# A change to a kernel

A Trainium2 kernel in raw Bass. Each change is traced through the code before it is run; then its result is given, and at the end why.

## The inputs

From the reference program:

~~~python
D_MODEL = 1024
BATCH = 1
SEQ = 256
DEPTH = 2
CHUNK = 64
N_META = 16
Q_BLOCK = 128
N_MIXERS = 2
MLA_HEADS = 16
MLA_Q_RANK = 384
MLA_KV_RANK = 256
MLA_NOPE = 64
MLA_ROPE = 32
MLA_V = 64
MLA_QK = MLA_NOPE + MLA_ROPE
ROPE_THETA = 10000.0
GLA_HEADS = 4
GLA_DK = D_MODEL // 2 // GLA_HEADS
GLA_DV = D_MODEL // GLA_HEADS
GLA_GATE_RANK = 16
GLA_TAU = 16.0
N_GROUPS = 4
EXPERTS_PER_GROUP = 8
N_EXPERTS = N_GROUPS * EXPERTS_PER_GROUP
TOP_K = 2
D_EXPERT = 256
EPS = 1e-6
N_MLA_LAYERS = (DEPTH + 1) // 2
N_GLA_LAYERS = DEPTH // 2
MLA_IN = MLA_Q_RANK + MLA_KV_RANK + MLA_ROPE
GLA_NK = GLA_HEADS * GLA_DK
GLA_NV = GLA_HEADS * GLA_DV
GLA_IN = 2 * GLA_NK + GLA_NV + GLA_GATE_RANK + GLA_NV
kernel_name = "hybrid_mla_gla_hmoe_streaming"
_drawn_inputs = setup_inputs
def setup_inputs(seed: int = 0) -> dict:
    key = jax.random.key(seed)
    ks = iter(jax.random.split(key, 40))
    f32 = jnp.float32
    def dense(shape, fan_in):
        return jax.random.normal(next(ks), shape, f32) * (fan_in ** -0.5)
    def gain(shape):
        return 1.0 + 0.01 * jax.random.normal(next(ks), shape, f32)
    def bias(shape, s):
        return s * jax.random.normal(next(ks), shape, f32)
    nm, ng = N_MLA_LAYERS, N_GLA_LAYERS
    return {
        "x": jax.random.normal(next(ks), (BATCH, SEQ, D_MODEL), f32),
        "meta_tokens": jax.random.normal(next(ks), (N_META, D_MODEL), f32),
        "norm_mix": gain((DEPTH, D_MODEL)),
        "norm_ffn": gain((DEPTH, D_MODEL)),
        "mla_w_in": dense((nm, D_MODEL, MLA_IN), D_MODEL),
        "mla_g_q": gain((nm, MLA_Q_RANK)),
        "mla_w_uq": dense((nm, MLA_Q_RANK, MLA_HEADS * MLA_QK), MLA_Q_RANK),
        "mla_g_kv": gain((nm, MLA_KV_RANK)),
        "mla_w_ukv": dense((nm, MLA_KV_RANK, MLA_HEADS * (MLA_NOPE + MLA_V)), MLA_KV_RANK),
        "mla_g_qn": gain((nm, MLA_QK)),
        "mla_g_kn": gain((nm, MLA_QK)),
        "mla_w_o": dense((nm, MLA_HEADS * MLA_V, D_MODEL), MLA_HEADS * MLA_V),
        "gla_w_in": dense((ng, D_MODEL, GLA_IN), D_MODEL),
        "gla_w_gate_up": dense((ng, GLA_GATE_RANK, GLA_NK), GLA_GATE_RANK),
        "gla_b_gate": bias((ng, GLA_NK), 0.1),
        "gla_g_out": gain((ng, GLA_DV)),
        "gla_w_o": dense((ng, GLA_NV, D_MODEL), GLA_NV),
        "moe_w_rg": dense((DEPTH, D_MODEL, N_GROUPS), D_MODEL),
        "moe_b_rg": bias((DEPTH, N_GROUPS), 0.01),
        "moe_w_re": dense((DEPTH, D_MODEL, N_EXPERTS), D_MODEL),
        "moe_b_re": bias((DEPTH, N_EXPERTS), 0.01),
        "moe_w_gate": dense((DEPTH, N_EXPERTS, D_MODEL, D_EXPERT), D_MODEL),
        "moe_w_up": dense((DEPTH, N_EXPERTS, D_MODEL, D_EXPERT), D_MODEL),
        "moe_w_down": dense((DEPTH, N_EXPERTS, D_EXPERT, D_MODEL), D_EXPERT),
    }
def setup_inputs(seed=0):
    import zlib
    import numpy as np
    out = dict(_drawn_inputs(seed))
    spreads = {}
    factors = {'mla_g_q': 5.239,
     'mla_g_kn': 3.108,
     'gla_g_out': 81.321,
     'moe_b_re': 3.875,
     'moe_b_rg': 2.756}
    for name, (base, spread) in spreads.items():
        noise = np.random.default_rng([zlib.crc32(name.encode()), seed]).standard_normal(out[name].shape)
        drawn = base * np.exp(spread * noise) if base else spread * noise
        out[name] = __import__('jax').numpy.asarray(drawn.astype(out[name].dtype))
    for name, factor in factors.items():
        out[name] = (out[name] * factor).astype(out[name].dtype)
    return out
~~~

## The kernel

This version passes the check below. Parts that the changes do not touch are left out, as marked.

~~~python
from contextlib import ExitStack
import numpy as np
import concourse.bass as bass
from concourse import mybir
F32 = mybir.dt.float32
I32 = mybir.dt.int32
ALU = mybir.AluOpType
ACT = mybir.ActivationFunctionType
AX = mybir.AxisListType
P = 128
D = 1024
KD = D // P
SEQ, META = 256, 16
POS = META + SEQ
CHUNK = 64
COL = [META, META + P, 0]
WID = [P, P, META]
EPS = 1e-6
HEADS, NOPE, ROPE, VD = 16, 64, 32, 64
QK = NOPE + ROPE
QR, KVR = 384, 256
ZA, ZB = QR, KVR + ROPE
MASK_ROWS = 2
BIG = 1e30
GH, GDK, GDV, GRANK, TAU = 4, 128, 256, 16, 16.0
SUB = 32
NSUB = SEQ // SUB
NG, EPG, NE, FE = 4, 8, 32, 256
SLOTS = 32
GE = 4
GROUPS = NE // GE
OFF = 1000.0
COMBINE = [0, 1, 7, 3, 4, 2]
LOOP_LINKS = 4
ROUNDS = -(-POS // SLOTS) - 1
def constants():
    parts, at, w = [], {}, 0
    def put(name, a):
        nonlocal w
        full = np.zeros((P, a.shape[1]), np.float32)
        full[:a.shape[0]] = a
        parts.append(full)
        at[name] = (w, w + a.shape[1])
        w += a.shape[1]
# ... lines 45 to 48 left out
    put("slot", np.tile(np.arange(SLOTS) - OFF, (P, 1)))
    put("first", np.tile(np.arange(NE, 0, -1), (P, 1)))
# ... lines 51 to 69 left out
    def __init__(self, eng, sem):
        self.eng, self.sem, self.n, self.base = eng, sem, 0, 0
    def __call__(self, ins):
        self.n += 1
        ins.then_inc(self.sem, 1)
        self.eng.wait_ge(self.sem, self.base + self.n)
def program(nc, a, out):
    with ExitStack() as ctx:
        build(nc, a, out, ctx)
def build(nc, a, out, ctx):
    def sb(name, shape, dt=F32):
        return ctx.enter_context(nc.sbuf_tensor(name, shape, dt))
    def sem(name):
        return ctx.enter_context(nc.semaphore(name))
    _, _, at = constants()
    CW = max(e for _, e in at.values())
    cst = sb("cst", [P, CW])
    def c(name):
        return cst[:, at[name][0]:at[name][1]]
    ident, before, ones = c("ident"), c("before"), c("ones")
# ... lines 90 to 92 left out
    PART = 8192
    ring = sb("ring", [P, 3 * PART])
    RA, RB, RD = (ring[:, i * PART:(i + 1) * PART] for i in range(3))
# ... lines 96 to 106 left out
    ARENA = 17300
    arena = sb("arena", [P, ARENA])
    top = [0]
    def take(*shape):
        n = int(np.prod(shape))
        assert top[0] + n <= ARENA, (top[0], n)
        v = arena[:, top[0]:top[0] + n]
        top[0] += n
        if len(shape) == 2:
            v = v.rearrange("p (a b) -> p a b", a=shape[0])
        if len(shape) == 3:
            v = v.rearrange("p (a b c) -> p a b c", a=shape[0], b=shape[1])
        return v
    L = take(3, NG + NE)
    E5 = take(3, NG + 1)
    le, eq, s1, s2, sel = (take(3, NE) for _ in range(5))
    rm, gates = take(3, NE + GE), take(3, NE + GE)
    mg, m1, m2, pm, w1, w2 = (take(3) for _ in range(6))
    g4 = take(3, NG)
# ... lines 126 to 131 left out
    GT = take(POS)
# ... lines 133 to 150 left out
    PR = COL[1] + POS + META
# ... lines 152 to 164 left out
    gk = [take(GH, POS) for _ in range(3)]
    glr = take(POS)
    gos, gor = take(2, GH), take(2, GH)
    attM = take(GH, SEQ)
    gla_end = top[0]
    gtq = gt[:, :, 0:SEQ]
    gsq = xflat[:, 2 * GH * POS:2 * GH * POS + GDV]
    att = xflat[:, 0:2 * GH * POS].rearrange("p (t g s) -> p t g s", t=2, g=GH)
    attT = [w.rearrange("p a b -> p (a b)")[:, o:o + 3 * P] for w in (ga, gt) for o in (0, 3 * P)]
    gyT = hT[:, :, 0:SEQ]
    print("ends", moe_end, mla_end, att_end, gla_end)
    ps = ctx.enter_context(nc.psum_tensor("ps", [P, 8, 512], F32))
    names = """in_h in_c in_small in_moe in_rows w_z w_q w_kv w_mo w_gqk w_gv w_gr w_go
        w_a w_b w_d a_read b_read d_read
        act_link dve_link dve_loop zeroed consts
        rstd_ok xn_act xn_dve xn_turned hT_ok
        z_done z_rstd z_kr z_scaled c_turned cT_ok tabs_ok
        q_done kv_done q_copied q_squared v_copied k_squared q_sums k_sums k_rstd k_scaled qk_ready
        qk_turned qT_ok kT_ok
        s_done s_shift p_exp p_scaled p_turned pt_act pt_dve pv_done o_copied mo_done mo_add
        g_job g_act g_dve g_abs g_log gq_dif gq_exp gq_ok gk_dif gk_exp gk_ok g_att g_attm g_rexp
        g_attT g_aT_act g_aT_dve g_o g_orstd g_y g_yT g_yTc go_done go_add
        lg_done lg_copied lg_turned e_dif e_exp sel_ok rank_done
        m_sg m_xg m_xe m_gT m_gTc m_exp m_hid m_hT m_hTc m_ya m_yd m_c m_add stored"""
    S = {n: sem(n) for n in names.split()}
    (in_h, in_c, in_small, in_moe, in_rows, w_z, w_q, w_kv, w_mo, w_gqk, w_gv, w_gr, w_go,
     w_a, w_b, w_d, a_read, b_read, d_read,
     act_link, dve_link, dve_loop, zeroed, consts,
     rstd_ok, xn_act, xn_dve, xn_turned, hT_ok,
     z_done, z_rstd, z_kr, z_scaled, c_turned, cT_ok, tabs_ok,
     q_done, kv_done, q_copied, q_squared, v_copied, k_squared, q_sums, k_sums, k_rstd, k_scaled, qk_ready,
     qk_turned, qT_ok, kT_ok,
     s_done, s_shift, p_exp, p_scaled, p_turned, pt_act, pt_dve, pv_done, o_copied, mo_done, mo_add,
     g_job, g_act, g_dve, g_abs, g_log, gq_dif, gq_exp, gq_ok, gk_dif, gk_exp, gk_ok, g_att, g_attm, g_rexp,
     g_attT, g_aT_act, g_aT_dve, g_o, g_orstd, g_y, g_yT, g_yTc, go_done, go_add,
     lg_done, lg_copied, lg_turned, e_dif, e_exp, sel_ok, rank_done,
     m_sg, m_xg, m_xe, m_gT, m_gTc, m_exp, m_hid, m_hT, m_hTc, m_ya, m_yd, m_c, m_add, stored) = S.values()
    def rep(ap, n):
        return ap.unsqueeze(2).to_broadcast([ap.shape[0], ap.shape[1], n])
    def rep3(ap, n):
        return ap.unsqueeze(3).to_broadcast([*ap.shape, n])
    def over(ap, n):
        return ap.unsqueeze(1).to_broadcast([ap.shape[0], n, ap.shape[1]])
    def flat(ap):
        return ap.rearrange("p a b -> p (a b)")
    NT = [3, 2]
    ADDS = [0, 2 * NT[0] * GROUPS, 2 * (NT[0] + NT[1]) * GROUPS]
    NORM_TILES = [3, 3, 3, 2]
    NB = [sum(NORM_TILES[:i]) for i in range(5)]
    H_DONE = [(in_h, 48), (mo_add, 6), (m_add, ADDS[1]), (go_add, 4)]
    N_SMALL, N_ROWS = 11, 2 * MASK_ROWS
    wz = ring[:, 0:KD * (ZA + ZB)].rearrange("p (k n) -> p k n", k=KD)
    o_q = KD * (ZA + ZB)
    wq = ring[:, o_q:o_q + 3 * HEADS * QK].rearrange("p (k n) -> p k n", k=3)
    o_kv = o_q + 3 * HEADS * QK
    wkv = ring[:, o_kv:o_kv + 2 * HEADS * (NOPE + VD)].rearrange("p (k n) -> p k n", k=2)
    o_sq = o_kv + 2 * HEADS * (NOPE + VD)
    sq = ring[:, o_sq:o_sq + HEADS * QK].rearrange("p (h f) -> p h f", h=HEADS)
    wmo, wqk, wv, wrr, wgo = (r.rearrange("p (k n) -> p k n", k=KD) for r in (RD, RA, RB, RD, RA))
    HK = KD // 2
    moeA, moeB = (r.rearrange("p (m e n) -> p m e n", m=2, e=GE) for r in (RA, RB))
    moeD = RD.rearrange("p (e n) -> p e n", e=GE)
    VO = 2 * GH * GDK
    LRO = VO + GH * GDV
    RO = LRO + GRANK
    JOBS = [("lr", 0, "act", 0)] + [("q", n, "act", 1 + n) for n in range(GH)]
    JOBS += [("a", n, "dve", (5 + n) % 8) for n in range(GH)] + [("k", n, "act", 1 + n) for n in range(GH)]
    JOBS += [("v", n, "act", (5 + n) % 8) for n in range(6)] + [("r", n, "dve", 4 + n) for n in range(4)]
    counts = {"act": 0, "dve": 0}
    emptied = []
    for _, _, who, _ in JOBS:
        counts[who] += 1
        emptied.append(({"act": g_act, "dve": g_dve}[who], counts[who]))
    before_me = [max((i for i in range(j) if JOBS[i][3] == JOBS[j][3]), default=None) for j in range(len(JOBS))]
    K_END, V_END, R_END = 13, 19, 23
    block = ctx.enter_context(nc.Block())
    @block.sync
    def _(sp):
        sp.dma_start(h[:, 0, :], a["x"][0, 0:P, :]).then_inc(in_h, 16)
        sp.dma_start(h[:, 1, :], a["x"][0, P:SEQ, :]).then_inc(in_h, 16)
        sp.wait_ge(zeroed, 1)
        sp.dma_start(h[0:META, 2, :], a["meta_tokens"]).then_inc(in_h, 16)
        sp.dma_start(cst[:, :], a["const"]).then_inc(in_c, 16)
        with nc.allow_non_contiguous_dma(reason="gains, a column per block"):
            for n in range(4):
                src = a["norm_mix" if n % 2 == 0 else "norm_ffn"][n // 2]
                sp.dma_start(gn[:, n, :], src.rearrange("(p k) -> p k", k=KD)).then_inc(in_small, 16)
            sp.dma_start(gc5[:, 0:3], a["mla_g_q"][0].rearrange("(p k) -> p k", k=3)).then_inc(in_small, 16)
            sp.dma_start(gc5[:, 3:5], a["mla_g_kv"][0].rearrange("(p k) -> p k", k=2)).then_inc(in_small, 16)
            sp.dma_start(gcol[0:NOPE, 0:1], a["mla_g_qn"][0, 0:NOPE].rearrange("(p o) -> p o", o=1)).then_inc(in_small, 16)
            sp.dma_start(gcol[0:NOPE, 1:2], a["mla_g_kn"][0, 0:NOPE].rearrange("(p o) -> p o", o=1)).then_inc(in_small, 16)
            sp.dma_start(bg[:, :], a["gla_b_gate"][0].rearrange("(g p) -> p g", p=P)).then_inc(in_small, 16)
        sp.dma_start(gqk[:, 0, :], a["mla_g_qn"].to_broadcast([P, QK])).then_inc(in_small, 16)
# ... lines 258 to 272 left out
        sp.dma_start(wgu[0:GRANK, :], a["gla_w_gate_up"][0]).then_inc(in_moe, 16)
        sp.dma_start(gout[:, :], a["gla_g_out"].to_broadcast([P, GDV])).then_inc(in_moe, 16)
        def experts(l, g, gate):
            for p, dst, read, lo, landed in ((0, moeA, a_read, 0, w_a), (1, moeB, b_read, HK, w_b)):
                for s, v in gate[p] if gate else [(read, g + GROUPS * l)]:
                    sp.wait_ge(s, v)
                for m, name in ((0, "moe_w_gate"), (1, "moe_w_up")):
                    src = a[name][l].rearrange("(g e) (p k) n -> g p e (k n)", e=GE, k=KD)
                    sp.dma_start(dst[:, m], src[bass.ds(g, 1), :, :, lo * FE:(lo + HK) * FE]
                                 .rearrange("g p e n -> (g p) e n")).then_inc(landed, 16)
            for s, v in gate[2] if gate else [(d_read, g + GROUPS * l)]:
                sp.wait_ge(s, v)
            src = a["moe_w_down"][l].rearrange("(g e) (p k) n -> g p e (k n)", e=GE, k=2)
            sp.dma_start(moeD, src[bass.ds(g, 1)].rearrange("g p e n -> (g p) e n")).then_inc(w_d, 16)
        def all_experts(l, gate):
            experts(l, 0, gate)
            with sp.Fori(1, GROUPS) as g:
                experts(l, g, None)
        all_experts(0, [[(q_done, 3)], [(kv_done, 3), (k_sums, 3)], [(mo_done, 6)]])
        gw_in = a["gla_w_in"][0].rearrange("(p k) n -> p k n", k=KD)
        sp.wait_ge(a_read, GROUPS)
        sp.dma_start(wqk, gw_in[:, :, 0:VO]).then_inc(w_gqk, 16)
        sp.wait_ge(b_read, GROUPS)
        sp.dma_start(wv, gw_in[:, :, VO:LRO]).then_inc(w_gv, 16)
        sp.wait_ge(d_read, GROUPS)
        sp.dma_start(wrr, gw_in[:, :, RO:RO + D]).then_inc(w_gr, 16)
        sp.wait_ge(g_job, K_END)
        sp.dma_start(wgo, a["gla_w_o"][0].rearrange("(k p) n -> p k n", p=P)).then_inc(w_go, 16)
        all_experts(1, [[(go_done, 4)], [(g_job, V_END)], [(g_job, R_END)]])
        for i in range(2):
            sp.wait_ge(m_add, ADDS[2] - 2 + 2 * i)
            sp.dma_start(out[0, i * P:(i + 1) * P, :], h[:, i, :]).then_inc(stored, 16)
        sp.wait_ge(stored, 32)
    @block.gpsimd
    def _(pool):
        pool.memset(h[:, 2, :], 0.0).then_inc(zeroed, 1)
        pool.memset(eps_b, EPS).then_inc(consts, 1)
        pool.memset(epsqk_b, QK * EPS).then_inc(consts, 1)
        pool.memset(one_b, 1.0).then_inc(consts, 1)
        pool.memset(vt[:, 2, :, :], 0.0).then_inc(zeroed, 1)
        pool.memset(gprod, 1.0).then_inc(zeroed, 1)
        pool.memset(scl, 0.0).then_inc(zeroed, 1)
        for i in range(2):
            pool.memset(mx[i], 0.0).then_inc(zeroed, 1)
            pool.memset(rs[i], 1.0).then_inc(zeroed, 1)
        pool.memset(L, 0.0).then_inc(zeroed, 1)
        pool.memset(rm, 0.0).then_inc(zeroed, 1)
        pool.memset(gates, 0.0).then_inc(zeroed, 1)
        pool.wait_ge(kT_ok, 12)
        pool.wait_ge(qT_ok, 12)
        for i in range(2):
            pool.memset(pT[i][:, 3 * P:], 0.0).then_inc(zeroed, 1)
        pool.wait_ge(m_add, ADDS[1])
        pool.memset(gv[:, 2, :], 0.0).then_inc(zeroed, 1)
        pool.memset(attM, 0.0).then_inc(zeroed, 1)
        pool.wait_ge(xn_turned, NB[3])
        pool.memset(att, 0.0).then_inc(zeroed, 1)
    @block.tensor
    def _(pe):
        def norm(n):
            for i in range(NORM_TILES[n]):
                if i == 1:
                    pe.wait_ge(xn_dve, n + 1)
                else:
                    pe.wait_ge(xn_act, 2 * n + 1 + i // 2)
                for k in range(KD):
                    R = WID[i]
                    dst = ps[:, 2 * i + k // 4, (k % 4) * P:(k % 4 + 1) * P] if i < 2 else ps[:, 4, k * R:(k + 1) * R]
                    mm = pe.transpose(dst, xn[0:R, i, k, :], ident[0:R, 0:R])
                mm.then_inc(xn_turned, 1)
        def project(src, w, tiles, done):
            for i in range(tiles):
                c0 = COL[i] if tiles == 3 else i * P
                for b in range(2):
                    for k in range(KD):
                        mm = pe.matmul(ps[0:WID[i], 2 * i + b, :], src[:, k, c0:c0 + WID[i]],
                                       w[:, k, b * 512:(b + 1) * 512], start=k == 0, stop=k == KD - 1)
                    mm.then_inc(done, 1)
        def mla():
            pe.wait_ge(w_z, 16)
            pe.wait_ge(hT_ok, 3)
            for i in range(3):
                for n0, n1, b in ((0, ZA, 5 + 2 * i), (ZA, ZA + ZB, 6 + 2 * i)):
                    for k in range(KD):
                        mm = pe.matmul(ps[0:WID[i], b % 8, 0:n1 - n0], hT[:, k, COL[i]:COL[i] + WID[i]],
                                       wz[:, k, n0:n1], start=k == 0, stop=k == KD - 1)
                mm.then_inc(z_done, 1)
            for i in range(3):
                pe.wait_ge(z_scaled, i + 1)
                if i:
                    pe.wait_ge(cT_ok, i)
                R = WID[i]
                for k in range(5):
# ... lines 366 to 398 left out
            def scores(hd):
                if hd >= 2:
                    pe.wait_ge(p_exp, hd - 1)
                o = 0
                for i, n in ((0, COL[1]), (1, POS), (2, META)):
                    mm = pe.matmul(ps[0:WID[i], hd % 2, o:o + n], qT[0:QK + MASK_ROWS, hd, COL[i]:COL[i] + WID[i]],
                                   kT[0:QK + MASK_ROWS, hd, 0:n], start=True, stop=True)
                    o += n
                mm.then_inc(s_done, 1)
# ... lines 408 to 420 left out
            def values(hd):
                pe.wait_ge(pt_dve, hd + 1)
                pe.wait_ge(pt_act, hd + 1)
                if hd % 2 == 0 and hd >= 4:
                    pe.wait_ge(o_copied, hd // 2 - 1)
                dst = ps[VD * (hd % 2):VD * (hd % 2) + VD, 6 + hd // 2 % 2, :]
                t = pT[hd % 2]
                pe.matmul(dst[:, 0:POS], vt[:, 2, hd, :], t[:, 3 * P:], start=True, stop=False)
                pe.matmul(dst[:, META:POS], vt[:, 0, hd, :], t[:, 0:2 * P], start=False, stop=False)
                pe.matmul(dst[:, COL[1]:POS], vt[:, 1, hd, :], t[:, 2 * P:3 * P], start=False, stop=True)\
                  .then_inc(pv_done, 1)
# ... lines 432 to 443 left out
        def moe(l):
            nt = NT[l]
            c0 = 0 if nt == 3 else META
            pe.wait_ge(hT_ok, NB[2 * l + 2])
            pe.wait_ge(in_moe, 16 * 11)
# ... lines 449 to 452 left out
            pe.wait_ge(lg_copied, l + 1)
            for i in range(nt):
                mm = pe.transpose(ps[0:WID[i], 6, (NG + NE) * i:(NG + NE) * (i + 1)],
                                  lgT[0:NG + NE, COL[i]:COL[i] + WID[i]], ident[0:NG + NE, 0:NG + NE])
            mm.then_inc(lg_turned, 1)
            pe.wait_ge(sel_ok, l + 1)
            for i in range(nt):
                for j in range(i + 1):
                    mm = pe.matmul(ps[:, 7, NE * i:NE * (i + 1)], before if j == i else ones[:, 0:P], sel[:, j, :],
                                   start=j == 0, stop=j == i)
            mm.then_inc(rank_done, 1)
            with pe.Fori(0, GROUPS) as g:
                done = g + GROUPS * l
                pe.wait_ge(m_sg, g + (GROUPS + 1) * l + 1)
                pe.wait_ge(m_add, 2 * nt * g + ADDS[l])
                for k in range(KD):
                    for i in range(nt):
                        mm = pe.matmul(ps[:, k // 4, (k % 4) * P:(k % 4 + 1) * P], xn[:, i, k, :], Sg[:, i, :],
                                       start=i == 0, stop=i == nt - 1)
                mm.then_inc(m_xg, 1)
                for i in range(nt):
                    R = WID[i]
# ... lines 475 to 501 left out
                pe.wait_ge(m_yd, done + 1)
                for i in range(nt):
                    for b in range(2):
                        pe.matmul(ps[0:WID[i], COMBINE[2 * i + b], :], GT[:, COL[i]:COL[i] + WID[i]],
                                  ysb[:, b * 512:(b + 1) * 512], start=True, stop=True).then_inc(m_c, 1)
        def gla():
            pe.wait_ge(hT_ok, NB[3])
# ... lines 509 to 589 left out
    def _(act):
        link = Links(act, act_link)
        def norm(n):
            act.wait_ge(*H_DONE[n])
            nt = NORM_TILES[n]
            for i in range(nt):
                ins = act.activation(xflat[:, i * D:(i + 1) * D], h[:, i, :], ACT.Square, scale=D ** -0.5,
                                     accum_out=ssq[:, i:i + 1])
            link(ins)
            link(act.activation(ssq[:, 0:nt], ssq[:, 0:nt], ACT.Ln, bias=eps_b))
            act.activation(rstd[:, 0:nt], ssq[:, 0:nt], ACT.Exp, scale=-0.5).then_inc(rstd_ok, 1)
            act.wait_ge(rstd_ok, n + 1)
            for i in range(0, nt, 2):
                act.activation(xn[:, i], h[:, i, :].rearrange("p (q k) -> p k q", k=KD), ACT.Copy,
                               scale=rstd[:, i:i + 1]).then_inc(xn_act, 1)
        def mla():
            sqf = flat(sq)
            for i in range(3):
                R = WID[i]
# ... lines 609 to 619 left out
            for i in range(3):
                R = WID[i]
                act.wait_ge(q_done, i + 1)
                for b in range(3):
                    ins = act.copy(flat(q_sb)[0:R, b * 512:(b + 1) * 512], ps[0:R, b, :])
                ins.then_inc(q_copied, 1)
                act.wait_ge(q_copied, i + 1)
                act.activation(sq[0:R], q_sb[0:R], ACT.Square, scale=QK ** -0.5).then_inc(q_squared, 1)
                act.wait_ge(kv_done, i + 1)
                for b in range(4):
                    ins = act.copy(vt[0:R, i, 4 * b:4 * b + 4, :],
                                   ps[0:R, 3 + b, :].rearrange("p (h f) -> p h f", h=4)[:, :, NOPE:])
                ins.then_inc(v_copied, 1)
                act.wait_ge(q_sums, i + 1)
                for b in range(4):
                    ins = act.activation(sq[0:R, 4 * b:4 * b + 4, 0:NOPE],
                                         ps[0:R, 3 + b, :].rearrange("p (h f) -> p h f", h=4)[:, :, 0:NOPE],
                                         ACT.Square, scale=QK ** -0.5)
                ins.then_inc(k_squared, 1)
                link(act.activation(qst[0:R, i, :], qst[0:R, i, :], ACT.Ln, scale=float(QK), bias=epsqk_b[0:R]))
                act.activation(scl[0:R, i, :], qst[0:R, i, :], ACT.Exp, scale=-0.5)
                act.wait_ge(k_sums, i + 1)
                link(act.activation(kst[0:R, i, :], kst[0:R, i, :], ACT.Ln, bias=eps_b[0:R]))
                act.activation(krst[0:R, i, :], kst[0:R, i, :], ACT.Exp, scale=-0.5).then_inc(k_rstd, 1)
                for n in range(4):
                    act.wait_ge(qk_turned, 8 * i + n + 1)
                    act.copy(qT[0:QK, 4 * n:4 * n + 4, COL[i]:COL[i] + R],
                             ps[0:QK, [7, 0, 1, 2][n], 0:4 * R].rearrange("p (h t) -> p h t", h=4)).then_inc(qT_ok, 1)
            def exps(hd):
                act.wait_ge(s_shift, hd + 1)
                if hd >= 2:
                    act.wait_ge(p_turned, hd - 1)
                o = 0
                for i, n in ((0, COL[1]), (1, POS), (2, META)):
                    R = WID[i]
                    ins = act.activation(prob[hd % 2][0:R, o:o + n], ps[0:R, hd % 2, o:o + n], ACT.Exp,
                                         bias=nb[hd % 2][0:R, i:i + 1], scale=scl[0:R, i, hd:hd + 1],
                                         accum_out=rs[hd % 2][0:R, i:i + 1])
                    o += n
                ins.then_inc(p_exp, 1)
            def meta_weights(hd):
                act.wait_ge(p_turned, hd + 1)
                if hd >= 2:
                    act.wait_ge(pv_done, hd - 1)
                act.copy(pT[hd % 2][0:META, 3 * P:], ps[0:META, 3 + 2 * (hd % 2), 0:POS]).then_inc(pt_act, 1)
            def heads_out(hp):
                act.wait_ge(pv_done, 2 * hp + 2)
                act.copy(oT[:, hp, :], ps[:, 6 + hp % 2, 0:POS]).then_inc(o_copied, 1)
            act.wait_ge(kT_ok, 12)
            act.wait_ge(zeroed, 13)
            exps(0)
            for hd in range(HEADS):
                if hd + 1 < HEADS:
                    exps(hd + 1)
                meta_weights(hd)
                if hd >= 3 and hd % 2:
                    heads_out((hd - 3) // 2)
            heads_out(HEADS // 2 - 1)
        def moe(l):
            c0 = 0 if NT[l] == 3 else META
            act.wait_ge(lg_done, l + 1)
            act.copy(lgT[0:NG + NE, c0:POS], ps[0:NG + NE, 5, 0:POS - c0]).then_inc(lg_copied, 1)
            act.wait_ge(e_dif, l + 1)
            act.activation(E5[:, 0:NT[l], :], E5[:, 0:NT[l], :], ACT.Exp).then_inc(e_exp, 1)
            with act.Fori(0, GROUPS) as g:
                done = g + GROUPS * l
                act.wait_ge(m_gT, done + 1)
                act.copy(GT[:, c0:POS], ps[:, 4, c0:POS]).then_inc(m_gTc, 1)
                act.wait_ge(b_read, done + 1)
                act.activation(ex, ps[:, 2, 0:FE], ACT.Exp, scale=-1.0).then_inc(m_exp, 1)
                act.wait_ge(m_hT, done + 1)
                act.copy(flat(hidT), ps[:, 3, 0:2 * P]).then_inc(m_hTc, 1)
                act.wait_ge(d_read, done + 1)
                act.copy(ysb[:, 0:512], ps[:, 5, :]).then_inc(m_ya, 1)
        def gla():
            def evac(j):
                kind, n, _, bank = JOBS[j]
                act.wait_ge(g_job, j + 1)
                b = ps[:, bank, :]
                if kind == "lr":
                    ins = act.copy(glr[0:GRANK, :], b[0:GRANK, 0:POS])
                elif kind == "q":
                    ins = act.mul(gqT[:, n, :], b[:, 0:SEQ], GDK ** -0.5)
                elif kind == "k":
                    ins = act.copy(gkT[:, n, :], b[:, 0:POS])
                else:
                    i, hb = divmod(n, 2)
                    ins = act.copy(gv[0:WID[i], i, hb * 512:(hb + 1) * 512], b[0:WID[i], :])
                ins.then_inc(g_act, 1)
            mine = [j for j in range(len(JOBS)) if JOBS[j][2] == "act"]
            act.wait_ge(m_add, ADDS[1])
            for j in mine[:5]:
                evac(j)
            act.wait_ge(g_abs, 1)
            link(act.activation(gt, gt, ACT.Exp, scale=-1.0))
            act.activation(gt, gt, ACT.Ln, bias=one_b).then_inc(g_log, 1)
            for j in mine[5:9]:
                evac(j)
            act.wait_ge(gq_dif, 1)
            act.activation(gtq, gtq, ACT.Exp, scale=1.0 / TAU).then_inc(gq_exp, 1)
            act.wait_ge(zeroed, 14)
            rest = mine[9:]
            for s in range(NSUB):
                n = META + SUB * (s + 1)
                act.wait_ge(gk_dif, s + 1)
                act.activation(gk[s % 3][:, :, 0:n], gk[s % 3][:, :, 0:n], ACT.Exp, scale=-1.0 / TAU).then_inc(gk_exp, 1)
                for _ in range(2 if s < 3 else 0):
                    evac(rest.pop(0))
                if s >= 4:
                    n = s - 4
                    act.wait_ge(g_job, V_END + n + 1)
                    act.activation(gr[:, n // 2, (n % 2) * 512:(n % 2 + 1) * 512], ps[:, 4 + n, :],
                                   ACT.Exp, scale=-1.0).then_inc(g_rexp, 1)
            act.wait_ge(zeroed, 15)
            for g in range(GH):
                act.wait_ge(g_attT, g + 1)
                act.copy(attM[0:META, g, :], ps[0:META, 2 * g + 1, 0:SEQ]).then_inc(g_aT_act, 1)
            for t in range(2):
                act.wait_ge(g_o, t + 1)
                for g in range(GH):
                    ins = act.activation(gsq, ps[:, 2 * t + g // 2, (g % 2) * GDV:(g % 2 + 1) * GDV],
                                         ACT.Square, scale=GDV ** -0.5, accum_out=gos[:, t, g:g + 1])
                    link(ins)
                link(act.activation(gos[:, t, :], gos[:, t, :], ACT.Ln, bias=eps_b))
                act.activation(gor[:, t, :], gos[:, t, :], ACT.Exp, scale=-0.5).then_inc(g_orstd, 1)
            for t in range(2):
                act.wait_ge(g_yT, t + 1)
                for b in range(2):
                    ins = act.copy(gyT[:, 4 * b:4 * b + 4, t * P:(t + 1) * P],
                                   ps[:, 4 + 2 * t + b, :].rearrange("p (k q) -> p k q", k=4))
                ins.then_inc(g_yTc, 1)
        act.wait_ge(consts, 3)
        norm(0)
        mla()
        norm(1)
        moe(0)
        norm(2)
        gla()
        norm(3)
        moe(1)
    @block.vector
    def _(dve):
        link = Links(dve, dve_link)
        TT, TS, STT = dve.tensor_tensor, dve.tensor_scalar, dve.scalar_tensor_tensor
        def norm(n):
            dve.wait_ge(rstd_ok, n + 1)
            TS(xn[:, 1], h[:, 1, :].rearrange("p (q k) -> p k q", k=KD), rstd[:, 1:2], None, ALU.mult).then_inc(xn_dve, 1)
            if n == 0:
                dve.wait_ge(in_small, 16 * N_SMALL)
            for i in range(NORM_TILES[n]):
                dve.wait_ge(xn_turned, NB[n] + i + 1)
                cols = slice(COL[i], COL[i] + WID[i])
                if i < 2:
                    for b in range(2):
                        ins = TT(hT[:, 4 * b:4 * b + 4, cols], ps[:, 2 * i + b, :].rearrange("p (k q) -> p k q", k=4),
                                 rep(gn[:, n, 4 * b:4 * b + 4], P), ALU.mult)
                else:
                    ins = TT(hT[:, :, cols], ps[:, 4, 0:KD * META].rearrange("p (k q) -> p k q", k=KD),
                             rep(gn[:, n, :], META), ALU.mult)
                ins.then_inc(hT_ok, 1)
        def mla():
            dve.wait_ge(in_c, 16)
            dve.wait_ge(zeroed, 11)
            cos, sin = (c(n).rearrange("p (t f) -> p t f", t=3) for n in ("cos", "sin"))
            for tab, trig, m in ((tcq, cos, 0), (tsq, sin, 0), (tck, cos, 1), (tsk, sin, 1)):
                TT(tab, trig, over(gqk[:, m, NOPE:], 3), ALU.mult)
            link(TT(gprod[0:NOPE, :], gcol[0:NOPE, 0:1], gcol[0:NOPE, 1:2], ALU.mult))
            H = ROPE // 2
            for i in range(3):
                R = WID[i]
                ba, bb = (5 + 2 * i) % 8, (6 + 2 * i) % 8
                dve.wait_ge(z_rstd, i + 1)
                if i:
                    dve.wait_ge(c_turned, i)
                TS(cq[0:R, 0:3, :], ps[0:R, ba, 0:QR].rearrange("p (q k) -> p k q", k=3), zrs[0:R, i, 0:1], None, ALU.mult)
                TS(cq[0:R, 3:5, :], ps[0:R, bb, 0:KVR].rearrange("p (q k) -> p k q", k=2), zrs[0:R, i, 1:2], None,
                   ALU.mult).then_inc(z_scaled, 1)
                dve.wait_ge(z_kr, i + 1)
                TT(rp[0:R, 0, 0:ROPE], kr[0:R, i, :], tck[0:R, i, :], ALU.mult)
                link(TT(rp[0:R, 1, 0:ROPE], kr[0:R, i, :], tsk[0:R, i, :], ALU.mult))
                TT(kr[0:R, i, 0:H], rp[0:R, 0, 0:H], rp[0:R, 1, H:ROPE], ALU.subtract)
                link(TT(kr[0:R, i, H:ROPE], rp[0:R, 0, H:ROPE], rp[0:R, 1, 0:H], ALU.add))
                dve.wait_ge(c_turned, i + 1)
                cols = slice(COL[i], COL[i] + R)
                TT(cT[:, 0:3, cols], ps[:, 3, 0:3 * R].rearrange("p (k q) -> p k q", k=3), rep(gc5[:, 0:3], R), ALU.mult)
                TT(cT[:, 3:5, cols], ps[:, 4, 0:2 * R].rearrange("p (k q) -> p k q", k=2), rep(gc5[:, 3:5], R),
                   ALU.mult).then_inc(cT_ok, 1)
            ra, rbb = (rp[:, m].rearrange("p (h f) -> p h f", h=HEADS) for m in range(2))
            for i in range(3):
                R = WID[i]
                dve.wait_ge(q_squared, i + 1)
                dve.tensor_reduce(qst[0:R, i, :], sq[0:R], AX.X, ALU.add).then_inc(q_sums, 1)
                x = q_sb[0:R, :, NOPE:QK]
                TT(ra[0:R], x, over(tcq[0:R, i, :], HEADS), ALU.mult)
                link(TT(rbb[0:R], x, over(tsq[0:R, i, :], HEADS), ALU.mult))
                TT(q_sb[0:R, :, NOPE:NOPE + H], ra[0:R, :, 0:H], rbb[0:R, :, H:ROPE], ALU.subtract)
                link(TT(q_sb[0:R, :, NOPE + H:QK], ra[0:R, :, H:ROPE], rbb[0:R, :, 0:H], ALU.add))
                dve.wait_ge(k_squared, i + 1)
                link(dve.tensor_reduce(kst[0:R, i, :], sq[0:R, :, 0:NOPE], AX.X, ALU.add))
                TS(kst[0:R, i, :], kst[0:R, i, :], krs[0:R, i:i + 1], None, ALU.add).then_inc(k_sums, 1)
                dve.wait_ge(k_rstd, i + 1)
                for b in range(4):
                    TT(k_sb[0:R, 4 * b:4 * b + 4, 0:NOPE], ps[0:R, 3 + b, :].rearrange("p (h f) -> p h f", h=4)[:, :, 0:NOPE],
                       rep(krst[0:R, i, 4 * b:4 * b + 4], NOPE), ALU.mult)
                TT(k_sb[0:R, :, NOPE:QK], over(kr[0:R, i, :], HEADS), rep(krst[0:R, i, :], ROPE), ALU.mult).then_inc(qk_ready, 1)
                for n in range(4):
                    dve.wait_ge(qk_turned, 8 * i + 4 + n + 1)
                    TS(kT[0:QK, 4 * n:4 * n + 4, COL[i]:COL[i] + R],
                       ps[0:QK, [7, 0, 1, 2][n], 0:4 * R].rearrange("p (h t) -> p h t", h=4),
                       gprod[0:QK, 0:1], None, ALU.mult).then_inc(kT_ok, 1)
            def shift(hd):
                dve.wait_ge(s_done, hd + 1)
                if hd >= 2:
                    dve.wait_ge(p_exp, hd - 1)
                o = 0
                for i, n in ((0, COL[1]), (1, POS), (2, META)):
                    ins = dve.tensor_reduce(mx[hd % 2][0:WID[i], i:i + 1], ps[0:WID[i], hd % 2, o:o + n], AX.X, ALU.max)
                    o += n
                link(ins)
                STT(nb[hd % 2], mx[hd % 2], -1.0, scl[:, :, hd], ALU.mult, ALU.mult).then_inc(s_shift, 1)
            def scale(hd):
                dve.wait_ge(p_exp, hd + 1)
                link(dve.reciprocal(ri[hd % 2], rs[hd % 2]))
                o = 0
                for i, n in ((0, COL[1]), (1, POS), (2, META)):
                    pr = prob[hd % 2][0:WID[i], o:o + n]
                    ins = TS(pr, pr, ri[hd % 2][0:WID[i], i:i + 1], None, ALU.mult)
                    o += n
                ins.then_inc(p_scaled, 1)
            def frame_weights(hd):
                dve.wait_ge(p_turned, hd + 1)
                if hd >= 2:
                    dve.wait_ge(pv_done, hd - 1)
                dve.tensor_copy(pT[hd % 2][:, 0:3 * P], ps[:, 2 + 2 * (hd % 2), 0:3 * P]).then_inc(pt_dve, 1)
# ... lines 854 to 866 left out
        def route(l):
            nt = NT[l]
            V = slice(0, nt)
            first = c("first")
            dve.wait_ge(lg_turned, l + 1)
            W = NG + NE
            src = ps[:, 6, 0:nt * W].rearrange("p (t n) -> p t n", t=nt)
            ins = TT(L[:, 0:2, :], src[:, 0:2, :], over(rb[:, l, :], 2), ALU.add)
            if nt == 3:
                ins = TT(L[0:META, 2, :], src[0:META, 2, :], rb[0:META, l, :], ALU.add)
            link(ins)
            def choose(x, best, out):
                n = x.shape[2]
                link(TT(out, x, rep(best, n), ALU.is_equal))
                link(TT(out, out, over(first[:, NE - n:], nt), ALU.mult))
                link(dve.tensor_reduce(pm[:, V], out, AX.X, ALU.max))
                link(TT(out, out, rep(pm[:, V], n), ALU.is_equal))
# ... lines 884 to 894 left out
            TT(E5[:, V, NG:], rep(m2[:, V], 1), rep(m1[:, V], 1), ALU.subtract).then_inc(e_dif, 1)
            choose(le[:, V, :], m2[:, V], s2[:, V, :])
            link(TT(sel[:, V, :], s1[:, V, :], s2[:, V, :], ALU.add))
            TT(sel[:, V, :], sel[:, V, :], rep(c("valid")[:, V], NE), ALU.mult).then_inc(sel_ok, 1)
            dve.wait_ge(e_exp, l + 1)
            link(dve.tensor_reduce(mg[:, V], E5[:, V, 0:NG], AX.X, ALU.add))
            e2 = E5[:, V, NG:].rearrange("p t o -> p (t o)")
            link(STT(m1[:, V], e2, 1.0, mg[:, V], ALU.add, ALU.mult))
            link(dve.reciprocal(w1[:, V], m1[:, V]))
            link(TT(w2[:, V], w1[:, V], e2, ALU.mult))
            TT(s1[:, V, :], s1[:, V, :], rep(w1[:, V], NE), ALU.mult)
            link(TT(s2[:, V, :], s2[:, V, :], rep(w2[:, V], NE), ALU.mult))
            TT(gates[:, V, 0:NE], s1[:, V, :], s2[:, V, :], ALU.add)
            dve.wait_ge(rank_done, l + 1)
            link(STT(rm[:, V, 0:NE], sel[:, V, :], -OFF, ps[:, 7, 0:nt * NE].rearrange("p (t n) -> p t n", t=nt),
                     ALU.mult, ALU.add))
        def moe(l):
            route(l)
            nt, n = NT[l], 2 * l + 1
            loop = Links(dve, dve_loop)
            def dispatch(e0, lk):
                s4, g4_ = (t[:, 0:nt, :].rearrange("p t (e s) -> p t e s", e=GE) for t in (Sg, Gg))
                slot = c("slot").unsqueeze(1).unsqueeze(1).to_broadcast([P, nt, GE, SLOTS])
                lk(TT(s4, slot, rep3(rm[:, 0:nt, e0], SLOTS), ALU.is_equal))
                TT(g4_, s4, rep3(gates[:, 0:nt, e0], SLOTS), ALU.mult).then_inc(m_sg, 1)
            dispatch(slice(0, GE), link)
            with dve.Fori(0, GROUPS) as g:
                done = g + GROUPS * l
                loop.base, loop.n = done * LOOP_LINKS, 0
                dve.wait_ge(m_xg, done + 1)
                for b in range(2):
                    ins = TT(xe[:, 4 * b:4 * b + 4, :], ps[:, b, :].rearrange("p (k q) -> p k q", k=4),
                             rep(gn[:, n, 4 * b:4 * b + 4], P), ALU.mult)
                ins.then_inc(m_xe, 1)
                dve.wait_ge(m_gT, done + 1)
                dispatch(bass.ds(GE * g + GE, GE), loop)
                dve.wait_ge(m_exp, done + 1)
                loop(TS(den, ex, 1.0, None, ALU.add))
                loop(dve.reciprocal(den, den))
                loop(TT(den, den, ps[:, 2, 0:FE], ALU.mult))
                TT(hid.rearrange("p k q -> p q k"), den.rearrange("p (q k) -> p q k", k=2),
                   ps[:, 2, FE:2 * FE].rearrange("p (q k) -> p q k", k=2), ALU.mult).then_inc(m_hid, 1)
                dve.wait_ge(d_read, done + 1)
                dve.tensor_copy(ysb[:, 512:], ps[:, 6, :]).then_inc(m_yd, 1)
                for i in range(nt):
                    for b in range(2):
                        dve.wait_ge(m_c, 2 * nt * g + (ADDS[l] + 2 * i + b + 1))
                        hh = h[0:WID[i], i, b * 512:(b + 1) * 512]
                        TT(hh, hh, ps[0:WID[i], COMBINE[2 * i + b], :], ALU.add).then_inc(m_add, 1)
                assert loop.n == LOOP_LINKS
        def gla():
            dve.wait_ge(m_add, ADDS[1])
            mine = [j for j in range(len(JOBS)) if JOBS[j][2] == "dve"]
            for j in mine[:4]:
                _, n, _, bank = JOBS[j]
                dve.wait_ge(g_job, j + 1)
                TS(ga[:, n, :], ps[:, bank, 0:POS], bg[:, n:n + 1], None, ALU.add).then_inc(g_dve, 1)
            dve.wait_ge(g_dve, 4)
            STT(flat(gt), flat(ga), -1.0, flat(ga), ALU.mult, ALU.max).then_inc(g_abs, 1)
            dve.wait_ge(g_log, 1)
            link(STT(flat(ga), flat(ga), 0.0, flat(gt), ALU.min, ALU.subtract))
            for g in range(GH):
                ins = dve.tensor_tensor_scan(gb[:, g, :], ones, ga[:, g, :], 0.0, ALU.mult, ALU.add)
            link(ins)
            blocks = gb[:, :, META:POS].rearrange("p g (s j) -> p g s j", s=NSUB)
            ref = blocks[:, :, :, SUB // 2 - 1:SUB // 2]
            tq4 = gtq.rearrange("p g (s j) -> p g s j", s=NSUB)
            TT(tq4, blocks, ref.to_broadcast([P, GH, NSUB, SUB]), ALU.subtract).then_inc(gq_dif, 1)
            def dif(s):
                n = META + SUB * (s + 1)
                if s >= 3:
                    dve.wait_ge(g_att, s - 2)
                TT(gk[s % 3][:, :, 0:n], gb[:, :, 0:n], ref[:, :, s, :].to_broadcast([P, GH, n]), ALU.subtract)\
                    .then_inc(gk_dif, 1)
            def mul(s):
                n = META + SUB * (s + 1)
                dve.wait_ge(gk_exp, s + 1)
                v = gk[s % 3][:, :, 0:n]
                TT(v, v, gkT[:, :, 0:n], ALU.mult).then_inc(gk_ok, 1)
            def masked(s):
                t, j = divmod(s, NSUB // 2)
                n = META + SUB * (s + 1)
                rows = slice(32 * j, 32 * j + 32)
                dve.wait_ge(g_att, s + 1)
                TT(att[rows, t, :, 0:n], ps[rows, 0:GH, 0:n],
                   over(c("causal")[rows, t * POS:t * POS + n], GH), ALU.mult).then_inc(g_attm, 1)
            dif(0)
            dve.wait_ge(gq_exp, 1)
            TT(gqT, gqT, gtq, ALU.mult).then_inc(gq_ok, 1)
            dif(1)
            dve.wait_ge(zeroed, 16)
            for s in range(NSUB):
                mul(s)
                if s >= 1:
                    masked(s - 1)
                if s + 2 < NSUB:
                    dif(s + 2)
            masked(NSUB - 1)
            for n in range(4):
                dve.wait_ge(g_rexp, n + 1)
                v = gr[:, n // 2, (n % 2) * 512:(n % 2 + 1) * 512]
                link(TS(v, v, 1.0, None, ALU.add))
                link(dve.reciprocal(v, v))
                TT(v, v, ps[:, 4 + n, :], ALU.mult).then_inc(g_dve, 1)
                dve.wait_ge(g_dve, 4 + n + 1)
                v2 = v.rearrange("p (g f) -> p g f", g=2)
                link(TT(v2, v2, over(gout[:, :], 2), ALU.mult))
            for g in range(GH):
                dve.wait_ge(g_attT, g + 1)
                dve.tensor_copy(attT[g], ps[:, 2 * g, 0:3 * P]).then_inc(g_aT_dve, 1)
            for t in range(2):
                dve.wait_ge(g_orstd, t + 1)
                for g in range(GH):
                    v = gr[:, t, g * GDV:(g + 1) * GDV]
                    ins = STT(v, ps[:, 2 * t + g // 2, (g % 2) * GDV:(g % 2 + 1) * GDV], gor[:, t, g:g + 1], v,
                              ALU.mult, ALU.mult)
                ins.then_inc(g_y, 1)
            for i in range(2):
                for b in range(2):
                    dve.wait_ge(go_done, 2 * i + b + 1)
                    hh = h[:, i, b * 512:(b + 1) * 512]
                    TT(hh, hh, ps[:, 2 * i + b, :], ALU.add).then_inc(go_add, 1)
        dve.wait_ge(in_h, 48)
        norm(0)
        mla()
        norm(1)
        moe(0)
        norm(2)
        gla()
        norm(3)
        moe(1)
NAMES = ["x", "meta_tokens", "norm_mix", "norm_ffn", "mla_w_in", "mla_g_q", "mla_w_uq", "mla_g_kv", "mla_w_ukv",
         "mla_g_qn", "mla_g_kn", "mla_w_o", "gla_w_in", "gla_w_gate_up", "gla_b_gate", "gla_g_out", "gla_w_o",
         "moe_w_rg", "moe_b_rg", "moe_w_re", "moe_b_re", "moe_w_gate", "moe_w_up", "moe_w_down"]
def kernel(**inputs):
    import concourse.bacc as bacc
    from concourse.bass_utils import run_bass_kernel_spmd
    nc = bacc.Bacc("TRN2", target_bir_lowering=False, num_devices=1)
    table, rows, _ = constants()
    arrays = {n: np.ascontiguousarray(inputs[n]) for n in NAMES}
    arrays["const"], arrays["mask_rows"] = table, rows
    aps = {n: nc.dram_tensor(f"in_{n}", v.shape, F32, kind="ExternalInput").ap() for n, v in arrays.items()}
    out = nc.dram_tensor("out_0", (1, SEQ, D), F32, kind="ExternalOutput").ap()
    program(nc, aps, out)
    r = run_bass_kernel_spmd(nc, [{f"in_{n}": v for n, v in arrays.items()}], core_ids=[0])
    return r.results[0]["out_0"]
~~~

## The check

Each version is built for the chip and then run in the instruction-level simulator with its race detector on. The run must end, and the outputs must be finite and agree with the reference within bounds. A version can fail by a data race, a semaphore race, a deadlock, NaN or inf, wrong values, a read of memory that it has not written, or a refusal by the build. The simulator fills memory that was never written with NaN and refuses most reads of bytes that still belong to an earlier tile. The race detector takes semaphore waits and drains, with what follows from them, as order. Queue order serves between TensorE's matmuls and transposes, except in the row-tile case below; on another engine it does not order a compute instruction's write after an earlier compute instruction's read, whatever the distance. It also counts as data races, when nothing orders them, two engines on one PSUM bank and 32-partition quadrant, reads included; two matmuls from different row tiles of one tiling mode into one bank and quadrant; and two Pool instructions in which different Q7 cores both read or both write the same 16 partitions, the cores being counted from each operand's start partition. A wait on an engine's compute instruction covers its earlier compute instructions. Most reads of SBUF or PSUM bytes last written under another tensor's name are refused, padding included.

## Change 1, to the kernel above

~~~diff
--- before.py
+++ after.py
@@ -208,7 +208,7 @@
     def flat(ap):
         return ap.rearrange("p a b -> p (a b)")
     NT = [3, 2]
-    ADDS = [0, 2 * NT[0] * GROUPS, 2 * (NT[0] + NT[1]) * GROUPS]
+    ADDS = [1, 1 + 2 * NT[0] * GROUPS, 1 + 2 * (NT[0] + NT[1]) * GROUPS]
     NORM_TILES = [3, 3, 3, 2]
     NB = [sum(NORM_TILES[:i]) for i in range(5)]
     H_DONE = [(in_h, 48), (mo_add, 6), (m_add, ADDS[1]), (go_add, 4)]
@@ -316,7 +316,7 @@
             pool.memset(mx[i], 0.0).then_inc(zeroed, 1)
             pool.memset(rs[i], 1.0).then_inc(zeroed, 1)
         pool.memset(L, 0.0).then_inc(zeroed, 1)
-        pool.memset(rm, 0.0).then_inc(zeroed, 1)
+        pool.memset(rm, 0.0).then_inc(m_add, 1)
         pool.memset(gates, 0.0).then_inc(zeroed, 1)
         pool.wait_ge(kT_ok, 12)
         pool.wait_ge(qT_ok, 12)
@@ -666,7 +666,7 @@
                 act.wait_ge(pv_done, 2 * hp + 2)
                 act.copy(oT[:, hp, :], ps[:, 6 + hp % 2, 0:POS]).then_inc(o_copied, 1)
             act.wait_ge(kT_ok, 12)
-            act.wait_ge(zeroed, 13)
+            act.wait_ge(zeroed, 12)
             exps(0)
             for hd in range(HEADS):
                 if hd + 1 < HEADS:
@@ -717,7 +717,7 @@
                 evac(j)
             act.wait_ge(gq_dif, 1)
             act.activation(gtq, gtq, ACT.Exp, scale=1.0 / TAU).then_inc(gq_exp, 1)
-            act.wait_ge(zeroed, 14)
+            act.wait_ge(zeroed, 13)
             rest = mine[9:]
             for s in range(NSUB):
                 n = META + SUB * (s + 1)
@@ -730,7 +730,7 @@
                     act.wait_ge(g_job, V_END + n + 1)
                     act.activation(gr[:, n // 2, (n % 2) * 512:(n % 2 + 1) * 512], ps[:, 4 + n, :],
                                    ACT.Exp, scale=-1.0).then_inc(g_rexp, 1)
-            act.wait_ge(zeroed, 15)
+            act.wait_ge(zeroed, 14)
             for g in range(GH):
                 act.wait_ge(g_attT, g + 1)
                 act.copy(attM[0:META, g, :], ps[0:META, 2 * g + 1, 0:SEQ]).then_inc(g_aT_act, 1)
@@ -779,7 +779,8 @@
                 ins.then_inc(hT_ok, 1)
         def mla():
             dve.wait_ge(in_c, 16)
-            dve.wait_ge(zeroed, 11)
+            dve.wait_ge(zeroed, 10)
+            dve.wait_ge(m_add, 1)
             cos, sin = (c(n).rearrange("p (t f) -> p t f", t=3) for n in ("cos", "sin"))
             for tab, trig, m in ((tcq, cos, 0), (tsq, sin, 0), (tck, cos, 1), (tsk, sin, 1)):
                 TT(tab, trig, over(gqk[:, m, NOPE:], 3), ALU.mult)
@@ -982,7 +983,7 @@
             dve.wait_ge(gq_exp, 1)
             TT(gqT, gqT, gtq, ALU.mult).then_inc(gq_ok, 1)
             dif(1)
-            dve.wait_ge(zeroed, 16)
+            dve.wait_ge(zeroed, 15)
             for s in range(NSUB):
                 mul(s)
                 if s >= 1:
~~~

### Trace

1. The diff, hunk by hunk.
- `ADDS` becomes [1, 49, 81] from [0, 48, 80] (`NT` = [3, 2], `GROUPS` = 8). It feeds waits on `m_add` and one on `m_c`.
- Pool: the memset of `rm` increments `m_add` instead of `zeroed`.
- ScalarE `mla`: `zeroed` 13 becomes 12.
- ScalarE `gla`: `zeroed` 14 becomes 13, and 15 becomes 14.
- VectorE `mla`: `zeroed` 11 becomes 10, and `dve.wait_ge(m_add, 1)` is added.
- VectorE `gla`: `zeroed` 16 becomes 15.

2. New counts of `zeroed` on Pool: `h` 1, `vt` 2, `gprod` 3, `scl` 4, `mx`/`rs` 5 to 8, `L` 9, `rm` none, `gates` 10, `pT` 11 and 12, `gv` 13, `attM` 14, `att` 15. Does each wait still name the same memset? VectorE's 10 is `gates` (old 11). ScalarE's 12 is the second `pT` (old 13), 13 is `gv` (old 14), 14 is `attM` (old 15). VectorE's 15 is `att` (old 16). `sp.wait_ge(zeroed, 1)` is still `h`. All five edited values land on their former memsets.

3. Is `rm` zeroed before VectorE writes it in `route` and reads it in `dispatch`? `dve.wait_ge(m_add, 1)` precedes both. At that point only Pool can have incremented `m_add`, since VectorE's own `.then_inc(m_add, 1)` instructions come later in its stream. The value 1 therefore means this memset.

4. Waits on `m_add`. The total is 1 + 48 + 32 = 81 = `ADDS[2]`.
- TensorE: `pe.wait_ge(m_add, 2 * nt * g + ADDS[l])`. Layer 0: g=0 needs 1 (the memset), g=1 needs 7 (memset plus six adds), g=7 needs 43. Layer 1: g=0 needs 49, g=1 needs 53, g=7 needs 77. Each equals the old value plus the memset.
- `H_DONE[2]`, Pool, ScalarE `gla` and VectorE `gla` wait for 49, which is all 48 adds of layer 0 plus the memset.
- SP: `ADDS[2] - 2 + 2 * i` gives 79 and 81. The last trip's adds bring 78, 79 (tile 0) and 80, 81 (tile 1), so each store follows its tile.
- Could different increments meet one value? The Pool increment is ordered before every VectorE increment by the new wait, so each value has one meaning.

5. The remaining printed use of `ADDS` is on another semaphore, in VectorE's `moe`:
`dve.wait_ge(m_c, 2 * nt * g + (ADDS[l] + 2 * i + b + 1))`.
The printed producer of `m_c` is TensorE's combine matmul into `ps[0:WID[i], COMBINE[2 * i + b], :]` with `.then_inc(m_c, 1)`, 2·nt per trip. The diff adds no increment to `m_c`. In the passing code, layer 0, g=0 waits for 1 to 6, matching six matmuls, and the last wait of layer 1 is 28 + 48 + 4 = 80, matching 48 + 32 matmuls. Is the shifted count reachable?

6. Layer 0, g=0, after the change. The waits become 2, 3, 4, 5, 6, 7.
- TensorE waits on `m_yd` for 1 and issues six matmuls into banks 0, 1, 7, 3, 4, 2, bringing `m_c` to 6.
- Adds 1 to 5 wait for 2 to 6. Each waits one matmul later than needed; its own bank is complete, and the banks still being written are different ones, so no bank conflict arises. `m_add` reaches 1 + 5 = 6.
- The sixth add (i=2, b=1, bank 2) waits for `m_c` ≥ 7.

7. Where would the seventh increment come from? From the first combine matmul of trip g=1. TensorE opens that trip with `pe.wait_ge(m_sg, ...)` for 2, already met by `dispatch` inside trip 0, and then `pe.wait_ge(m_add, 7)`. `m_add` stands at 6, and its seventh increment is the sixth add, held behind `m_c` ≥ 7. Pool adds nothing more to `m_add`; it stops at `pool.wait_ge(m_add, ADDS[1])` for 49. VectorE waits on TensorE and TensorE waits on VectorE: a closed cycle in the first trip. Middle trips have the same form (g=3 would need 25 with 24 produced), and the final wait of 81 exceeds the total of 80.

8. The other engines stall behind it: ScalarE at `act.wait_ge(m_gT, 2)` in trip 1, and SP later at a `a_read`, `b_read` or `d_read` wait in `experts`.

9. Lines 475 to 501 of TensorE's `moe` and the `gla` lines on TensorE are left out; the cycle in step 7 rests on the printed waits and the count of step 5. No operand, shape or allocation changes, and the added instruction is a wait between two other waits and the table multiplies.

10. Weighing. The `zeroed` and `m_add` renumbering closes in steps 2 to 4, and nothing before the expert loop loses an order. The `m_c` wait inherits the offset of 1 from `ADDS` without a matching increment. The cycle forms on every schedule, at the sixth add of layer 0, trip 0, with no earlier race found. The forecast is a deadlock.

Verdict before the run: it deadlocks (chance of passing: 2 in 100).

### Result

The version deadlocked.

~~~text
DeadlockException: Deadlock detected!
simulate(): machine quiescent with 48 timeline(s) still parked — deadlock:
  core 0 I-1818: parked on SemWait { wait: SyncWait { sync_type: semaphore, id: 195, ant_name: Some("m_gT"), wait_mode: sem_ge_reg, wait_value: None, wait_reg: Some("Activation_tmp_1815") }, receive_overhead_ns: 8 }
  core 0 I-188: parked on SemWait { wait: SyncWait { sync_type: semaphore, id: 204, ant_name: Some("m_add"), wait_mode: sem_ge_imm, wait_value: Some(49), wait_reg: None }, receive_overhead_ns: 35 }
  core 0 I-2520: parked on SemWait { wait: SyncWait { sync_type: semaphore, id: 203, ant_name: Some("m_c"), wait_mode: sem_ge_reg, wait_value: None, wait_reg: Some("DVE_tmp_2517") }, receive_overhead_ns: 7 }
  core 0 I-2818: parked on SemWait { wait: SyncWait { sync_type: semaphore, id: 116, ant_name: Some("a_read"), wait_mode: sem_ge_reg, wait_value: None, wait_reg: Some("SP_SP_all_experts_fori_96_i_snap_99") }, receive_overhead_ns: 0 }
[cut]
~~~

## Trying a fix

Step 7 found this cycle. I-2520 is VectorE's parked `m_c` wait, offset by the new `ADDS[l]`; I-188 is Pool at `m_add` 49, I-1818 ScalarE at `m_gT`. The repair must take the memset's 1 out of the `m_c` count alone, since every `m_add` wait needs it.

~~~diff
--- before.py
+++ after.py
@@ -940,5 +940,5 @@
                 for i in range(nt):
                     for b in range(2):
-                        dve.wait_ge(m_c, 2 * nt * g + (ADDS[l] + 2 * i + b + 1))
+                        dve.wait_ge(m_c, 2 * nt * g + (ADDS[l] + 2 * i + b))
                         hh = h[0:WID[i], i, b * 512:(b + 1) * 512]
                         TT(hh, hh, ps[0:WID[i], COMBINE[2 * i + b], :], ALU.add).then_inc(m_add, 1)
~~~

The waits on `m_c` return to 1 to 6 in the first trip and end at 80, the number of combine matmuls, so the sixth add no longer waits for the next trip. Waits on `m_add` keep the memset's 1 and match steps 2 to 4. The remaining risk is a use of `ADDS`, `m_add` or `zeroed` in a left-out line, or a semaphore race between Pool's increment and VectorE's; the added wait orders that pair. Chance of passing: 90 in 100.

The patched version passed the check.

The pass confirms that the `m_c` wait was the fault, and that the `m_add` and `zeroed` renumbering holds as written, left-out lines included; the patched version was not run on a chip. The patch cures the fault: each add again waits for its own matmul. It gives up no overlap and no part of the change. A separate base for `m_c`, left at [0, 48, 80], would serve too.

## Why change 1 failed

The rule comes from the code: a wait value must be reachable by increments of its own semaphore that do not themselves depend on that wait. The 7 lies within the 80 combine matmuls of the program, but the seventh could come only after the add that waited for it. `ADDS` was the base for both `m_add` and `m_c`, which was sound while its first entry was 0 and both semaphores rose by 2 * nt a trip. The arithmetic holds on a chip as well: the Trainium skill, "Debugging Trainium Hangs", names unsatisfiable semaphore waits as a cause of hangs.

The trace in hindsight. Steps 5 to 7 decided it, and they hold: step 5 found `ADDS` in the wait on `m_c`, and step 7 closed the cycle. The message bears out step 8: SP parks on `a_read` and ScalarE on `m_gT`. Step 7 relied on the left-out TensorE lines adding nothing to `m_c`; step 9 named some of those lines. The hang and the pass after the one-line repair agree with that. The patched version keeps the renumbering of steps 2 to 4 unchanged.

To carry over. When a change shifts a shared base constant because one semaphore gains an increment, list every wait that uses the constant and recount each against the increments of its own semaphore that can come before it.
